# A change to a kernel

A Trainium2 kernel in raw Bass. Each change is traced through the code before it is run; then its result is given, and at the end why.

## The inputs

From the reference program:

~~~python
D_MODEL = 1024
BATCH = 1
SEQ = 512
DEPTH = 1
DEC_BATCH = 1
DEC_SEQ = 32
PAST_LEN = 512
CHUNK = 64
Q_BLOCK = 128
EPS = 1e-6
NEG = -1e30
H_A = 8
DK_A = 64
DV_A = 2 * DK_A
H_B = 8
DK_B = 64
DV_B = 64
N_BUCKETS = 32
MAX_DIST = 128
N_BRANCH = 2
N_KEYS = 128
N_EXPERTS = N_KEYS * N_KEYS
PEER_HEADS = 8
PEER_TOPK = 16
D_QUERY = 256
PEER_BLOCK = 256
QA_W = H_A * 2 * DK_A
KA_W = H_A * 2 * DK_A
VA_W = H_A * DV_A
QB_W = H_B * DK_B
KB_W = H_B * DK_B
VB_W = H_B * DV_B
F_W = H_B
G_W = N_BRANCH * D_MODEL
PROJ_WIDTH = QA_W + KA_W + VA_W + QB_W + KB_W + VB_W + F_W + G_W
kernel_name = "diff_fox_peer_streaming_encoder_step"
_drawn_inputs = setup_inputs
def setup_inputs(seed: int = 0) -> dict:
    key = jax.random.key(seed)
    ks = jax.random.split(key, 26)
    f32 = jnp.float32
    def nrm(k, shape, scale):
        return jax.random.normal(k, shape, f32) * scale
    return {
        "x_prompt": nrm(ks[0], (BATCH, SEQ, D_MODEL), 1.0),
        "x_sample": nrm(ks[1], (DEC_BATCH, DEC_SEQ, D_MODEL), 1.0),
        "cache_a_k": nrm(ks[2], (DEPTH, DEC_BATCH, PAST_LEN, H_A, 2, DK_A), 1.0),
        "cache_a_v": nrm(ks[3], (DEPTH, DEC_BATCH, PAST_LEN, H_A, DV_A), 1.0),
        "cache_b_k": nrm(ks[4], (DEPTH, DEC_BATCH, PAST_LEN, H_B, DK_B), 1.0),
        "cache_b_v": nrm(ks[5], (DEPTH, DEC_BATCH, PAST_LEN, H_B, DV_B), 1.0),
        "cache_b_logf": jax.nn.log_sigmoid(3.0 + nrm(ks[6], (DEPTH, DEC_BATCH, PAST_LEN, H_B), 0.5)),
        "rel_bias": nrm(ks[7], (N_BUCKETS, H_A), 0.5),
        "w_in": nrm(ks[8], (DEPTH, D_MODEL, PROJ_WIDTH), D_MODEL ** -0.5),
        "b_f": 3.0 + nrm(ks[9], (DEPTH, H_B), 0.5),
        "lam_q1": nrm(ks[10], (DEPTH, DK_A), 0.1),
        "lam_k1": nrm(ks[11], (DEPTH, DK_A), 0.1),
        "lam_q2": nrm(ks[12], (DEPTH, DK_A), 0.1),
        "lam_k2": nrm(ks[13], (DEPTH, DK_A), 0.1),
        "subln_g": 1.0 + nrm(ks[14], (DEPTH, DV_A), 0.05),
        "w_pa": nrm(ks[15], (DEPTH, VA_W, D_MODEL), VA_W ** -0.5),
        "w_pb": nrm(ks[16], (DEPTH, VB_W, D_MODEL), VB_W ** -0.5),
        "w_o": nrm(ks[17], (DEPTH, D_MODEL, D_MODEL), D_MODEL ** -0.5),
        "norm1_g": 1.0 + nrm(ks[18], (DEPTH, D_MODEL), 0.05),
        "norm2_g": 1.0 + nrm(ks[19], (DEPTH, D_MODEL), 0.05),
        "peer_wq": nrm(ks[20], (DEPTH, D_MODEL, PEER_HEADS * D_QUERY), D_MODEL ** -0.5),
        "peer_subkeys": nrm(ks[21], (DEPTH, PEER_HEADS, 2, N_KEYS, D_QUERY // 2), (D_QUERY // 2) ** -0.5),
        "peer_u": nrm(ks[22], (DEPTH, N_EXPERTS, D_MODEL), D_MODEL ** -0.5),
        "peer_v": nrm(ks[23], (DEPTH, N_EXPERTS, D_MODEL), PEER_HEADS ** -0.5),
        "final_g": 1.0 + nrm(ks[24], (D_MODEL,), 0.05),
    }
def setup_inputs(seed=0):
    import zlib
    import numpy as np
    out = dict(_drawn_inputs(seed))
    spreads = {}
    factors = {'cache_b_logf': 4.621, 'lam_q1': 6.36}
    for name, (base, spread) in spreads.items():
        noise = np.random.default_rng([zlib.crc32(name.encode()), seed]).standard_normal(out[name].shape)
        drawn = base * np.exp(spread * noise) if base else spread * noise
        out[name] = __import__('jax').numpy.asarray(drawn.astype(out[name].dtype))
    for name, factor in factors.items():
        out[name] = (out[name] * factor).astype(out[name].dtype)
    return out
~~~

## The kernel

This version passes the check below. Parts that the changes do not touch are left out, as marked.

~~~python
import math
from contextlib import ExitStack
import concourse.bass as bass
import numpy as np
from concourse import mybir
F32 = mybir.dt.float32
I32 = mybir.dt.int32
U32 = mybir.dt.uint32
ALU = mybir.AluOpType
ACT = mybir.ActivationFunctionType
AX = mybir.AxisListType
P = 128
D = 1024
KT = D // P
SEQ = 512
DEC = 32
PAST = 512
NTOK = SEQ + DEC
TILES = 5
HEADS = 8
DKA = 64
DVA = 128
# ... lines 23 to 30 left out
SLOTS = HEADS * TOPK
# ... lines 32 to 35 left out
RING = 8
BLOCK = 4
HALF = BLOCK // 2
DIAGS = 9
STAGES = 3
QK_SCALE = DKA ** -0.5
REL = 384
AREA = 5120
QA, KA, VA, QB, KB, VB, FL, GL = 0, 1024, 2048, 3072, 3584, 4096, 4608, 4616
PROJ = [("f", FL, 0)]
PROJ += [("qa", QA + c, c // P) for c in range(0, 1024, CW)]
PROJ += [("qb", QB + c, c // P) for c in range(0, 512, CW)]
Q_CHUNKS = len(PROJ)
PROJ += [("g", GL + c, c // P) for c in range(0, 2048, CW)]
PROJ += [("ka", KA + c, c // P) for c in range(0, 1024, CW)]
PROJ += [("kb", KB + c, c // P) for c in range(0, 512, CW)]
PROJ += [("va", VA + c, c) for c in range(0, 1024, CW)]
PROJ += [("vb", VB + c, c) for c in range(0, 512, CW)]
CHUNKS = len(PROJ)
GROUPS = [(0,), (1, 2, 3, 4)]
# ... lines 56 to 61 stand in the diff
    return P * (t + 1) if t < TILES - 1 else NTOK
STEPS = [[v] for v in range(8)] + [[v, v + 1] for v in range(8, 16, 2)]
ATTEND, NORM_O, TURN_O = 1, 1 + len(STEPS) + 2, 2 + len(STEPS) + 2
YPROJ = TURN_O + 1
OPROJ = YPROJ + 4
NORM_X = OPROJ + 4
TURN_X = NORM_X + 1
QPROJ = TURN_X + 1
SCORE = QPROJ + 8
TOP = SCORE + 1
PIECES = TOP + 11
def score_tasks(v):
    return (2 * v, 2 * v + 1) if v < 8 else (v + 8,)
def weight_items(event):
    what, i, p = event
    if what == "project":
        return [("z", p - 1) if p else ("f", 0)]
    if what != "front":
        return []
# ... lines 81 to 87 left out
def weight_of(event):
# ... lines 89 to 91 left out
    if p == 0:
        return 12.0 if i == TILES - 1 else 4.0
    if ATTEND <= p < NORM_O:
# ... lines 95 to 100 left out
def wait_of(p):
    if ATTEND <= p < NORM_O or p >= TOP:
# ... lines 103 to 113 left out
    return out
def make_plan():
    plan = [("norm_h", 0, 0), ("turn_h", 0, 0), ("lambdas", 0, 0)]
    for i in range(HEADS):
        plan += [("project", 0, i), ("toeplitz", i, 0)]
    norms = [("bias", 0, 0)]
    for t in range(1, TILES):
        norms += [("norm_h", t, 0)] + ([("load_x", t + 1, 0)] if t + 1 < TILES else []) + [("turn_h", t, 0)]
    chunks = [("project", 0, i) for i in range(HEADS, CHUNKS)]
    for n, part in enumerate(spread(chunks, lambda e: 1.0, len(norms))):
        plan += part + [norms[n]]
    fronts = [("front", 0, p) for p in range(PIECES)]
    early = CHUNKS - LATER
    total, done, n = sum(wait_of(p) for p in range(PIECES)), 0.0, 0
    for event in fronts:
        plan.append(event)
        done += wait_of(event[2])
        while n < early and (event is fronts[-1] or n < early * done / total):
            plan.append(("project", 1, n))
# ... lines 133 to 140 stand in the diff
                plan.append(("finish", t - 1, 0))
            plan += parts[b] if b < len(parts) else []
        if t == TILES - 2:
            plan += [("pack", t + 1, 0), ("finish", t, 0)]
    plan += [("experts", TILES - 1, b) for b in range(SLOTS // 4 // HALF)]
    return plan + [("finish", TILES - 1, 0)]
def cols_of_group(g):
    return sum(rows_of(t) for t in GROUPS[g])
def units_of(g, i):
    kind = PROJ[i][0]
    if kind == "f":
        return [(0,)]
    if kind in ("va", "vb"):
        return [GROUPS[g][j:j + 2] for j in range(0, len(GROUPS[g]), 2)]
    return [(0, 1)] if 2 * cols_of_group(g) <= 512 else [(0,), (1,)]
UNITS, SAVES = {}, {}
_n = _m = 0
for _g in range(len(GROUPS)):
    for _i in range(CHUNKS):
# ... lines 160 to 172 left out
def beside():
    out, stage, at = {}, "attend", None
    last = max(n for n, event in enumerate(PLAN) if event[0] == "front")
    for n, (what, i, p) in enumerate(PLAN):
        if what == "experts":
            at = (i, p)
            out[at] = stage if n < last else "nothing"
        elif at and what == "project":
            out[at] = stage = "project"
        elif at and what == "front":
            stage = "attend" if p < NORM_O else "route" if p >= TOP else "project"
            if p in (NORM_O, TURN_O, NORM_X, TURN_X):
                stage = "turn"
            out[at] = stage
            if p == PIECES - 1:
                stage = "nothing"
    return out
ON_VECTOR = {"project": (0, 1, 2, 3, 4, 5, 6, 7), "attend": (1, 3, 6), "route": (), "turn": (), "nothing": (1, 4, 6)}
def adder_counts():
    counts, out, stage = {"tensor": 0, "vector": 0}, [], beside()
    for s in range(SLOTS * (TILES - 1) + SLOTS // 4):
# ... lines 194 to 197 left out
ADDERS = adder_counts()
# ... lines 199 to 226 left out
class FrontArea:
    def __init__(self, M):
# ... lines 229 to 241 left out
        self.cand = M[:, 3072:5120].rearrange("p (h a b) -> p h a b", h=HEADS, a=TOPK)
# ... lines 243 to 246 left out
        self.top2 = M[:, 2816:2944].rearrange("p (h s) -> p h s", h=HEADS)
# ... lines 248 to 251 left out
def build(nc, d):
    with ExitStack() as ctx:
        def sb(name, shape, dt=F32):
            return ctx.enter_context(nc.sbuf_tensor(name, shape, dt))
# ... lines 256 to 258 left out
            return ctx.enter_context(nc.psum_tensor(name, [P, n], F32))
        ring_all = sb("ring", [P, RING * 2 * D])
        ring = ring_all[:, :].rearrange("p (r n) -> p r n", r=RING)
        qT = sb("qT", [P, 12, P])
        qaT, qbT = qT[:, 0:8, :], qT[:, 8:12, :]
        kaT = sb("kaT", [P, 8, NTOK])
        kbT = sb("kbT", [P, 4, NTOK])
        va = sb("va", [P, TILES, HEADS * DVA])
        vb = sb("vb", [P, TILES, HEADS * DVB])
        wbuf = sb("wbuf", [P, WBUFS, KT, CW])
        bias = sb("bias", [P, HEADS, 2 * P])
        x2 = sb("x2", [P, D])
        xb = sb("xb", [P, 2, D])
        spread_g = sb("spread_g", [P, 2, P])
        ident = sb("ident", [P, P])
        causal = sb("causal", [P, P])
        sel32 = sb("sel32", [P, DEC])
        iota16 = sb("iota16", [P, TOPK])
        colg1 = sb("colg1", [P, KT])
        colsub = sb("colsub", [P, 1])
# ... lines 279 to 291 stand in the diff
        dots = sb("dots", [P, RING])
        gel = sb("gel", [P, RING])
        gelw = sb("gelw", [P, RING])
        diag = sb("diag", [P, DIAGS, P])
        nmax = sb("nmax", [P, 24])
        rsum = sb("rsum", [P, 24])
        rinv = sb("rinv", [P, 24])
        coef = sb("coef", [P, 8])
        sst = sb("sst", [P, 16])
        sstat = sb("sstat", [P, 16])
        newton = sb("newton", [P, 8])
        F = sb("F", [P, AREA])
        flog = F[0:16, 2560:2560 + NTOK]
        ones16 = F[0:16, 3136:3136 + NTOK]
        cscan = F[0:16, 3712:3712 + NTOK]
        rbb = ring_all[0:N_BUCKETS, 0:1024].rearrange("p (h q) -> p h q", h=HEADS)
        rb = ring_all[0:N_BUCKETS, 1024:1032]
        hot = ring_all[0:N_BUCKETS, 1056:1056 + REL]
        toep = ring_all[:, 1536:2304].rearrange("p (b n) -> p b n", b=2)
        lamw = ring_all[:, 2304:2304 + 4 * DKA]
# ... lines 312 to 326 left out
        ps = [ps_all[:, 0:512], ps_all[:, 512:1024]]
# ... lines 328 to 334 left out
        x_landed = [sem(f"x_landed{t}") for t in range(TILES)]
# ... lines 336 to 368 left out
        scored = sem("scored")
# ... lines 370 to 398 left out
        staged = [sem(f"staged{i}") for i in range(STAGES)]
        slot_free = sem("slot_free")
        row_landed = [sem(f"row_landed{r}") for r in range(RING)]
        seeded = sem("seeded")
# ... lines 403 to 412 left out
        y_ready = sem("y_ready")
        summed = sem("summed")
# ... lines 415 to 417 left out
        skew = nc.dram_tensor("skew", (HEADS, P * (REL + 1)), F32, kind="Internal").ap()
        zT = nc.dram_tensor("zT", (1536 + 2 * D, NTOK), F32, kind="Internal").ap()
# ... lines 420 to 435 left out
        def score_bank(t, n):
            if t == TILES - 1:
                return (ps_all, pz_all)[n % 2]
            return banks(t)[n % 4]
        def score_banks(t):
            return 4 if t < TILES - 1 else 2
        def wait_saved(engine, g, chunks=CHUNKS):
# ... lines 443 to 447 left out
        def _(sp):
# ... lines 449 to 458 left out
            def save_kv():
# ... lines 460 to 462 left out
                sp.dma_start(d["o_va"][0:SEQ, :].rearrange("(k p) n -> p k n", p=P), va[:, 0:4, :]).then_inc(kv_saved, 16)
                sp.dma_start(d["o_va"][SEQ:NTOK, :], va[0:DEC, 4, :]).then_inc(kv_saved, 16)
                sp.dma_start(d["o_vb"][0:SEQ, :].rearrange("(k p) n -> p k n", p=P), vb[:, 0:4, :]).then_inc(kv_saved, 16)
                sp.dma_start(d["o_vb"][SEQ:NTOK, :], vb[0:DEC, 4, :]).then_inc(kv_saved, 16)
            last_z = max(n for n, (kind, piece) in enumerate(WEIGHTS) if kind == "z")
            for n, (kind, piece) in enumerate(WEIGHTS):
                if n == last_z + 1:
                    save_kv()
                if n == WBUFS:
                    sp.dma_start(va[64:96, TILES - 1, :], d["norm2_g"].broadcast_to([32, D])).then_inc(rows_landed, 16)
                    sp.dma_start(va[96:128, TILES - 1, :], d["final_g"].rearrange("(o n) -> o n", o=1).broadcast_to([32, D])
# ... lines 474 to 480 left out
        def _(pool):
            nc.gpsimd.memset(ident[:, :], 0.0).then_inc(zeroed, 1)
            nc.gpsimd.memset(causal[:, :], 0.0).then_inc(zeroed, 1)
# ... lines 484 to 491 left out
            nc.gpsimd.affine_select(out=ident[:, :], in_=ident[:, :], compare_op=ALU.not_equal, fill=1.0,
                                    base=0, pattern=[[-1, P]], channel_multiplier=1).then_inc(consts, 1)
            nc.gpsimd.affine_select(out=causal[:, :], in_=causal[:, :], compare_op=ALU.is_ge, fill=NEG,
# ... lines 495 to 500 left out
            def gather(k, a, slot, waits):
# ... lines 502 to 505 left out
                pool.indirect_dma_start(
                    out=ring[:, slot, :], out_offset=None, in_=d["uv"],
                    in_offset=bass.IndirectOffsetOnAxis(ap=stage[:, a, k:k + 1], axis=0),
                ).then_inc(row_landed[slot], 16)
            def experts(t, b, h):
                s0 = SLOTS * t + BLOCK * b
                q = s0 // BLOCK
                a = q % STAGES
                if b == 0 and h == 0:
# ... lines 515 to 517 left out
                    if t == TILES - 1:
                        pool.wait_ge(packed, 16 * 9)
                if h == 0:
                    if q >= STAGES:
                        pool.wait_ge(dotted, s0 - BLOCK * (STAGES - 1))
                    nc.gpsimd.tensor_copy(stage[:, a, :], idx[:, t % 2, BLOCK * b:BLOCK * b + BLOCK]
                                          ).then_inc(staged[a], 1)
                    pool.wait_ge(staged[a], q // STAGES + 1)
                for k in range(HALF * h, HALF * h + HALF):
                    s = s0 + k
                    waits = []
                    if s >= RING:
                        who, count = ADDERS[s - RING]
                        waits = [(dotted, s - RING + 1), (adders[who], count)]
                    gather(k, a, s % RING, waits)
# ... lines 533 to 536 left out
        def _(act):
# ... lines 538 to 559 left out
            def load_bias(_, __):
                for saved in skew_saved:
                    act.wait_ge(saved, 16 * (HEADS // 2))
                for h in range(HEADS):
# ... lines 564 to 572 left out
            def norm_h(t, _):
# ... lines 574 to 577 left out
                rms_sum(x2[0:r, :], xin[0:r, t % 2, :], r, t)
# ... lines 579 to 589 left out
            def project(g, i):
                n = cols_of_group(g)
                kind, col, f0 = PROJ[i]
                for m, unit in enumerate(units_of(g, i)):
# ... lines 594 to 603 left out
                    elif kind in ("va", "vb"):
                        dst = va if kind == "va" else vb
# ... lines 606 to 609 left out
                    else:
# ... lines 611 to 615 left out
                        else:
                            b, turn = (SAVES[g, i] + m) % ZSTAGES, (SAVES[g, i] + m) // ZSTAGES
                            if turn:
                                act.wait_ge(z_saved[b], 16 * turn)
# ... lines 620 to 637 left out
            def load_past_logf():
                act.wait_ge(route_ready, TILES - 1)
                for r in range(2):
                    act.dma_start(flog[8 * r:8 * r + 8, 0:PAST], d["clfT"]).then_inc(clogf_landed, 16)
            def load_cache():
                act.wait_ge(pv_done, 16 * (TILES - 1))
# ... lines 644 to 646 left out
                act.dma_start(va[:, 0:4, :], d["cva"].rearrange("(k p) n -> p k n", p=P)).then_inc(cache_landed, 16)
                act.dma_start(vb[:, 0:4, :], d["cvb"].rearrange("(k p) n -> p k n", p=P)).then_inc(cache_landed, 16)
            def attend(t, s):
                nq, nk = rows_of(t), keys_of(t)
                for u in STEPS[s - 1] if 1 <= s <= len(STEPS) else ():
# ... lines 652 to 654 left out
                    full = nk // P
                    if nk % P:
                        nc.scalar.activation(fa(t).aT[0:nk % P, u % 2, full * nq:full * nq + nq],
                                             pt[0:nk % P, full * nq:full * nq + nq], ACT.Copy
# ... lines 659 to 661 left out
                for v in STEPS[s] if s < len(STEPS) else ():
                    for n in score_tasks(v):
# ... lines 664 to 667 left out
                        nc.scalar.activation(fa(t).prob[0:nq, n % 4, 0:nk], score_bank(t, n)[0:nq, 0:nk], ACT.Exp,
# ... lines 669 to 680 left out
            def front(t, p):
                nq = rows_of(t)
                if p == 0:
# ... lines 684 to 688 left out
                    if t == TILES - 1:
                        load_past_logf()
                elif ATTEND <= p < NORM_O:
                    attend(t, p - ATTEND)
# ... lines 693 to 695 left out
                elif p == TURN_O:
# ... lines 697 to 704 left out
                    if 1 <= t < TILES - 1:
                        load_q(t + 1)
                    if t == TILES - 2:
                        load_cache()
                elif p == NORM_X:
# ... lines 710 to 712 left out
                    rms_sum(xb[0:nq, t % 2, :], x2[0:nq, :], nq, 0)
# ... lines 714 to 730 left out
                elif p == PIECES - 1:
# ... lines 732 to 735 left out
            def pack_sample():
                t = TILES - 1
# ... lines 738 to 744 left out
            def gelu(slot, count):
                act.wait_ge(dotted, count)
                nc.scalar.activation(gel[:, slot:slot + 1], dots[:, slot:slot + 1], ACT.Gelu).then_inc(gelued, 1)
            def make_diag(t, s):
                slot, j, n = s % RING, s % SLOTS, ADDERS[s][1]
                made = MAKERS[s][1]
                act.wait_ge(gelued, s + 1)
                nc.scalar.activation(gelw[:, slot:slot + 1], gel[:, slot:slot + 1], ACT.Copy,
# ... lines 753 to 756 left out
                nc.scalar.activation(diag[:, (n - 1) % DIAGS, :], ident[:, :], ACT.Copy,
                                     scale=gelw[:, slot:slot + 1]).then_inc(diag_scaled, 1)
            def experts(t, b, h):
                s0 = SLOTS * t + BLOCK * b + HALF * h
                for s in range(s0, s0 + HALF):
                    gelu(s % RING, s + 1)
# ... lines 763 to 765 left out
            def finish(t):
                nq = rows_of(t)
                act.wait_ge(summed, t + 1)
# ... lines 769 to 771 left out
                act.wait_ge(y_ready, t + 1)
# ... lines 773 to 776 left out
            act_stages = {"toeplitz": toeplitz, "bias": load_bias, "lambdas": lambdas, "load_x": load_x, "norm_h": norm_h, "turn_h": turn_h, "project": project, "front": front}
# ... lines 778 to 788 left out
            act.wait_ge(y_saved, 16 * TILES)
        @block.tensor
        def _(pe):
# ... lines 792 to 798 left out
            def spread_row(nq, row):
                for c, bank in enumerate((pt, po)):
                    last = nc.tensor.matmul(bank[0:nq, 0:512], spread_g[64:128, row, 0:nq],
                                            va[64:128, TILES - 1, c * 512:(c + 1) * 512], start=True, stop=True)
# ... lines 803 to 811 left out
            def turn_h(t, _):
                r = rows_of(t)
                pe.wait_ge(x_normed, t + 1)
                if t:
                    pe.wait_ge(toep_copied, HEADS)
                    pe.wait_ge(h_stored, 8 * t)
                for half, bank in enumerate((pt, po)):
                    for k in range(4):
                        f = 4 * half + k
                        last = nc.tensor.transpose(bank[:, k * r:(k + 1) * r], xin[0:r, t % 2, f * P:(f + 1) * P],
                                                   ident[0:r, 0:r])
                    last.then_inc(h_turned, 1)
            def project(g, i):
# ... lines 825 to 829 left out
                for m, unit in enumerate(units_of(g, i)):
# ... lines 831 to 834 left out
                    for j, x in enumerate(unit):
                        for k in range(KT):
                            if kind in ("va", "vb"):
                                r = rows_of(x)
                                out, left, right = bank[0:r, j * CW:(j + 1) * CW], hT[g][:, k, h_cols(x)], wb[:, k, :]
                            else:
                                w = 16 if kind == "f" else P
                                left = wb.rearrange("p k c -> p (k c)")[:, 16 * k:16 * k + 16] if kind == "f" else wb[:, k, x * P:x * P + w]
                                out, right = bank[0:w, j * n:(j + 1) * n], hT[g][:, k, :]
                            last = nc.tensor.matmul(out, left, right, start=(k == 0), stop=(k == KT - 1))
                    last.then_inc(z_mm, 1)
                pe.wait_ge(z_mm, UNITS[g, i + 1] if i + 1 < CHUNKS else UNITS[g, CHUNKS])
                pe.sem_inc(w_used, 1)
            def attend(t, step_):
                nq, nk = rows_of(t), keys_of(t)
                cols = slice(0, nq)
                bank = min(nk, 512)
                if step_ == 0:
                    if t:
                        pe.wait_ge(sc_stored, 4 * t)
                    pe.wait_ge(z_stored, UNITS[group_of(t), CHUNKS])
                    pe.wait_ge(h_stored, 8 * TILES)
                    pe.wait_ge(bias_ready, 1)
                    pe.wait_ge(q_landed, 16 * (t + 1))
# ... lines 859 to 866 stand in the diff
                        pe.wait_ge(exped, 24 * t + n - back + 1)
                    s = score_bank(t, n)
                    if n < 16:
                        h, m = n // 2, n % 2
                        half = slice(64 * m, 64 * m + 64)
                        q, kk = qaT[half, h, cols], kaT[half, h, :]
                    else:
                        h = n - 16
                        half = slice(64 * (h % 2), 64 * (h % 2) + 64)
                        q, kk = qbT[half, h // 2, cols], kbT[half, h // 2, :]
                    nc.tensor.matmul(s[0:nq, 0:bank], q, kk[:, 0:bank], start=True, stop=False)
                    if nk > 512:
                        nc.tensor.matmul(s[0:nq, 512:nk], q, kk[:, 512:nk], start=True, stop=False)
                    if n < 16:
                        if t == 0:
                            last = nc.tensor.matmul(s[0:nq, 0:P], ident[0:nq, 0:nq], bias[0:nq, h, P:2 * P],
                                                    start=False, stop=True)
                        elif nk > 512:
                            nc.tensor.matmul(s[0:nq, 512 - P:512], ident[0:nq, 0:nq], bias[0:nq, h, 0:P],
                                             start=False, stop=True)
                            last = nc.tensor.matmul(s[0:nq, 512:nk], ident[0:nq, 0:nq], bias[0:nq, h, P:P + nk - 512],
                                                    start=False, stop=True)
                        else:
                            last = nc.tensor.matmul(s[0:nq, nk - 2 * P:nk], ident[0:nq, 0:nq], bias[0:nq, h, :],
                                                    start=False, stop=True)
                    else:
                        fq = foxq[:, h, 0:nq]
                        nc.tensor.matmul(s[0:nq, 0:bank], fq, ckey[:, 0:bank], start=False, stop=nk > 512)
                        if nk > 512:
                            nc.tensor.matmul(s[0:nq, 512:nk], fq, ckey[:, 512:nk], start=False, stop=False)
                        last = nc.tensor.matmul(s[0:nq, nk - nq:nk], ident[0:nq, 0:nq], causal[0:nq, 0:nq],
                                                start=False, stop=True)
                    last.then_inc(scored, 1)
                tiles = [(j, min(P, nk - P * j)) for j in range((nk + P - 1) // P)]
                def turn(u):
                    if u < 8:
                        pe.wait_ge(merged_maps, 8 * t + u + 1)
                        p = fa(t).prob[:, (2 * u) % 4, :]
                    else:
                        pe.wait_ge(exped, 24 * t + u + 8 + 1)
                        p = fa(t).prob[:, (u + 8) % 4, :]
                    if u >= 1:
                        pe.wait_ge(turn_stored, 16 * t + u)
                        if nk % P:
                            pe.wait_ge(tail_stored, u)
                    for j, w in tiles:
                        last = nc.tensor.transpose(pt[0:w, j * nq:(j + 1) * nq], p[0:nq, j * P:j * P + w],
                                                   ident[0:nq, 0:nq])
                    last.then_inc(turned, 1)
                def pv(u, second):
                    pe.wait_ge(turn_stored, 16 * t + u + 1)
                    if nk % P:
                        pe.wait_ge(tail_stored, u + 1)
                    if u >= 1 and not second:
                        pe.wait_ge(o_stored, 16 * t + u)
                    dv = DVA if u < 8 else DVB
                    o0 = DVB if second else 0
                    for j, w in tiles:
                        v_ = va[0:w, j, u * DVA:(u + 1) * DVA] if u < 8 else vb[0:w, j, (u - 8) * DVB:(u - 7) * DVB]
# ... lines 926 to 931 stand in the diff
                        for n in score_tasks(v):
                            scores(n)
                coming = step_ + ahead
                todo = [n for v in (STEPS[coming] if coming < len(STEPS) else []) for n in score_tasks(v)]
                before = STEPS[step_ - 1] if 1 <= step_ <= len(STEPS) else []
                for i in range(max(len(todo), len(before))):
                    if i < len(todo):
                        scores(todo[i])
                    if i < len(before):
                        turn(before[i])
                for i in range(len(before)):
                    pv(before[i], i == 1)
            def streamed(t):
                return P
            def turn_o(t, j):
                nq = rows_of(t)
                dst = po if j == 1 else pt
                for k in range(4):
                    src = fa(t).ob[0:nq, k * P:(k + 1) * P] if j == 0 else fa(t).oa[0:nq, (4 * j - 4 + k) * P:(4 * j - 3 + k) * P]
                    last = nc.tensor.transpose(dst[:, k * nq:(k + 1) * nq], src, ident[0:nq, 0:nq])
                last.then_inc(o_turned, 1)
            def front(t, p):
                nq = rows_of(t)
                if ATTEND <= p < NORM_O:
                    attend(t, p - ATTEND)
# ... lines 957 to 999 left out
                elif p == TURN_X:
# ... lines 1001 to 1003 left out
                    for half, bank in enumerate((pt, po)):
                        for k in range(4):
                            f = 4 * half + k
                            last = nc.tensor.transpose(bank[:, k * nq:(k + 1) * nq],
                                                       xb[0:nq, t % 2, f * P:(f + 1) * P], ident[0:nq, 0:nq])
# ... lines 1009 to 1034 left out
            def seed(t):
# ... lines 1036 to 1040 left out
                for c in range(2):
                    last = nc.tensor.matmul(acc[0:nq, c * 512:(c + 1) * 512], ident[0:nq, 0:nq],
                                            x2[0:nq, c * 512:(c + 1) * 512], start=True, stop=False,
                                            skip_group_check=True)
                last.then_inc(seeded, 1)
            def add_v(t, slot, parity, maker, count):
                nq = rows_of(t)
                pe.wait_ge(diag_scaled if maker == "scalar" else coef_set, count)
                for c in range(2):
                    last = nc.tensor.matmul(acc[0:nq, c * 512:(c + 1) * 512], diag[:, parity, 0:nq],
                                            ring[:, slot, D + c * 512:D + (c + 1) * 512],
                                            start=False, stop=False, skip_group_check=True)
                last.then_inc(v_added, 1)
            def close(t):
                nq = rows_of(t)
                pick = ident if t < TILES - 1 else sel32
# ... lines 1057 to 1061 left out
                last.then_inc(summed, 1)
                coming = min(t + 1, TILES - 1)
                pe.wait_ge(xbT_stored, 2 * coming + 2)
                spread_row(nq, 1).then_inc(gf_spread, 1)
            def experts(t, b, h):
                for k in range(HALF * h, HALF * h + HALF):
                    s = SLOTS * t + BLOCK * b + k
                    who, n = ADDERS[s]
                    if who == "tensor":
                        add_v(t, s % RING, (n - 1) % DIAGS, *MAKERS[s])
                if b == slots_of(t) // BLOCK - 1 and h:
                    close(t)
            pe_stages = {"toeplitz": toeplitz, "turn_h": turn_h, "project": project, "front": front}
            held = None
            for what, t, p in PLAN:
                if what in ("experts", "finish") and held and not (what == "finish" and t < TILES - 1):
# ... lines 1078 to 1086 left out
        def _(dve):
# ... lines 1088 to 1110 left out
            nc.vector.tensor_copy(rbb, rb.rearrange("p (h o) -> p h o", o=1).broadcast_to([N_BUCKETS, HEADS, P])
# ... lines 1112 to 1124 left out
            def mask_bias(_, __):
                dve.wait_ge(bias_landed, 16 * HEADS)
                nc.vector.memset(bias[0:CHUNK, :, 2 * P - CHUNK:2 * P], NEG).then_inc(bias_ready, 1)
            def decay_operands(n, src, k0, nq, q0, c0):
                step(nc.vector.tensor_scalar(ckey[:, k0:k0 + n], src, decay[:, 0:1], decay[:, 1:2],
# ... lines 1130 to 1143 left out
                    prompt = min(n, SEQ - c0)
                    if g:
                        dve.wait_ge(logf_saved, 16 * g)
                    step(nc.vector.memset(ones_g[:, 0:n], 1.0))
                    dve.wait_ge(z_stored, UNITS[g, 1])
                    step(nc.vector.tensor_scalar(fx[:, 0:n], fx[:, 0:n], 0.0, None, ALU.min))
                    nc.vector.tensor_tensor(flog_g[:, 0:n], fx[:, 0:n], fe[:, 0:n], ALU.subtract).then_inc(flog_ready, 1)
                    dve.wait_ge(flog_ready, g + 1)
                    if prompt < n:
                        step(nc.vector.tensor_copy(lfs[:, :], flog_g[:, prompt:n]))
                    step(nc.vector.tensor_tensor_scan(cscan_g[:, 0:prompt], ones_g[:, 0:prompt], flog_g[:, 0:prompt],
                                                      carry[:, 0:1] if g else 0.0, ALU.mult, ALU.add))
                    step(nc.vector.tensor_copy(carry[:, :], cscan_g[:, prompt - 1:prompt]))
                    decay_operands(prompt, cscan_g[:, 0:prompt], c0, prompt, 0, c0)
            def open_attention(t):
                nq = rows_of(t)
                if t == TILES - 1:
                    step(nc.vector.memset(ones16, 1.0))
                    dve.wait_ge(clogf_landed, 32)
# ... lines 1163 to 1170 stand in the diff
            def attend(t, s):
                nq, nk = rows_of(t), keys_of(t)
                if s == 0:
                    open_attention(t)
                for u in STEPS[s - 1] if 1 <= s <= len(STEPS) else ():
                    if u < 8:
                        dve.wait_ge(exped, 24 * t + 2 * u + 2)
                        step(nc.vector.reciprocal(rinv[0:nq, 2 * u:2 * u + 2], rsum[0:nq, 2 * u:2 * u + 2]))
                        step(nc.vector.tensor_scalar(coef[0:nq, u:u + 1], rinv[0:nq, 2 * u + 1:2 * u + 2],
                                                     rsum[0:nq, 2 * u:2 * u + 1], neglam[0:nq, :], ALU.mult, ALU.mult))
                        p0, p1 = fa(t).prob[0:nq, (2 * u) % 4, 0:nk], fa(t).prob[0:nq, (2 * u + 1) % 4, 0:nk]
                        nc.vector.scalar_tensor_tensor(p0, p1, coef[0:nq, u:u + 1], p0, ALU.mult, ALU.add
                                                       ).then_inc(merged_maps, 1)
                    else:
                        dve.wait_ge(exped, 24 * t + u + 9)
                        step(nc.vector.reciprocal(rinv[0:nq, u + 8:u + 9], rsum[0:nq, u + 8:u + 9]))
                for i, u in enumerate(STEPS[s - 2] if s >= 2 else ()):
                    dve.wait_ge(pv_done, 16 * t + STEPS[s - 2][-1] + 1)
                    dv = DVA if u < 8 else DVB
                    dst = fa(t).oa[0:nq, u * DVA:(u + 1) * DVA] if u < 8 else fa(t).ob[0:nq, (u - 8) * DVB:(u - 7) * DVB]
                    r = 2 * u if u < 8 else u + 8
                    nc.vector.tensor_scalar(dst, po[0:nq, DVB * i:DVB * i + dv], rinv[0:nq, r:r + 1],
                                            None, ALU.mult).then_inc(o_stored, 1)
                for v in STEPS[s] if s < len(STEPS) else ():
                    for n in score_tasks(v):
                        dve.wait_ge(scored, 24 * t + n + 1)
                        nc.vector.tensor_reduce(nmax[0:nq, n:n + 1], score_bank(t, n)[0:nq, 0:nk], AX.X, ALU.max,
                                                negate=True).then_inc(maxed, 1)
            def merge(t, c):
                nq = rows_of(t)
                if c == 0:
                    dve.wait_ge(gates_landed, 16 * (t + 1))
                for f in (2 * c, 2 * c + 1):
                    dve.wait_ge(y_mm, 8 * t + f + 1)
                    step(nc.vector.tensor_tensor(fa(t).mT[:, f, 0:nq], banks(t)[f % 4][:, 0:nq], fa(t).gates[:, f, 0:nq], ALU.mult))
                    step(nc.vector.tensor_tensor(fa(t).ybg[:, 0:nq], banks(t)[f % 4][:, P:P + nq], fa(t).gates[:, 8 + f, 0:nq],
                                                 ALU.mult))
                    nc.vector.tensor_tensor(fa(t).mT[:, f, 0:nq], fa(t).mT[:, f, 0:nq], fa(t).ybg[:, 0:nq], ALU.add
                                            ).then_inc(m_stored, 1)
                    dve.wait_ge(m_stored, 8 * t + f + 1)
# ... lines 1211 to 1216 stand in the diff
            def max8(vals, src, count, half):
                for j in range(count):
                    last = nc.vector.max(vals(j)[:, 8 * half:8 * half + 8], src(j))
                step(last)
            def index8(vals, index, src, count, half):
                for j in range(count):
                    last = nc.vector.max_index(index(j)[:, 8 * half:8 * half + 8], vals(j)[:, 8 * half:8 * half + 8],
                                               src(j))
                step(last)
            def strike8(vals, src, count):
                for j in range(count):
                    last = nc.vector.match_replace(src(j), vals(j)[:, 0:8], src(j), -3.0e38)
                step(last)
            def top(t, i):
                nq = rows_of(t)
                par = t % 2
                v1, i1, s1_ = (lambda j: fa(t).top1[0:nq, j, :]), (lambda j: fa(t).ix1[0:nq, j, :]), (lambda j: fa(t).sc[0:nq, j, :])
                flat = fa(t).cand.rearrange("p h a b -> p h (a b)")
                pos = fa(t).pos2.rearrange("p (h s) -> p h s", h=HEADS)
# ... lines 1236 to 1248 left out
                elif i == 5:
                    s4 = fa(t).top1[0:nq].rearrange("p (h b) s -> p h b s", b=2)
                    s1 = s4[:, :, 0, :].rearrange("p h (s o) -> p h s o", o=1).broadcast_to([nq, HEADS, TOPK, TOPK])
                    s2 = s4[:, :, 1, :].rearrange("p h (o s) -> p h o s", o=1).broadcast_to([nq, HEADS, TOPK, TOPK])
                    step(nc.vector.tensor_tensor(fa(t).cand[0:nq], s1, s2, ALU.add))
                    max8(v2, s2_, HEADS, 0)
                elif i == 6:
                    index8(v2, i2, s2_, HEADS, 0)
                    strike8(v2, s2_, HEADS)
                elif i == 7:
                    max8(v2, s2_, HEADS, 1)
                    index8(v2, i2, s2_, HEADS, 1)
                    nc.vector.tensor_tensor(fa(t).cand[0:nq, :, 0, :], fa(t).top2[0:nq], fa(t).top2[0:nq, :, 0:1]
                                            .broadcast_to([nq, HEADS, TOPK]), ALU.subtract).then_inc(g_shift, 1)
                elif i in (8, 9):
# ... lines 1264 to 1273 left out
                    oh = fa(t).onehot[0:nq].rearrange("p (h s) a -> p h s a", h=HEADS)
                    keys = i4[:, :, b, :].rearrange("p h (o a) -> p h o a", o=1).broadcast_to([nq, HEADS, TOPK, TOPK])
                    step(nc.vector.tensor_tensor(oh, oh, keys, ALU.mult))
                    step(nc.vector.tensor_reduce(fa(t).e12[0:nq, b, :], fa(t).onehot[0:nq], AX.X, ALU.add))
                else:
# ... lines 1279 to 1285 left out
                    nc.vector.tensor_tensor(gw[0:nq, par, :].rearrange("p (h s) -> p h s", h=HEADS), gexp,
                                            sstat[0:nq, 0:8].rearrange("p (h o) -> p h o", o=1)
                                            .broadcast_to([nq, HEADS, TOPK]), ALU.mult).then_inc(route_ready, 1)
            def front(t, p):
                nq = rows_of(t)
                if ATTEND <= p < NORM_O:
                    attend(t, p - ATTEND)
                elif p == NORM_O:
                    dve.wait_ge(o_stored, 16 * t + 16)
                    step(nc.vector.tensor_tensor(fa(t).sq[0:nq, :], fa(t).oa[0:nq, :], fa(t).oa[0:nq, :], ALU.mult))
                    step(nc.vector.tensor_reduce(sst[0:nq, 0:8], fa(t).sq[0:nq, :].rearrange("p (h e) -> p h e", h=HEADS),
                                                 AX.X, ALU.add))
                    rms_mean(nq, 0, 8, DVA, from_act=False)
                elif p == TURN_O:
                    rms_invert(nq, 0, 8)
                    oa_h = fa(t).oa[0:nq, :].rearrange("p (h e) -> p h e", h=HEADS)
                    nc.vector.tensor_tensor(oa_h, oa_h, sstat[0:nq, 0:8].rearrange("p (h o) -> p h o", o=1)
                                            .broadcast_to([nq, HEADS, DVA]), ALU.mult).then_inc(oa_normed, 1)
# ... lines 1304 to 1311 left out
                elif p == TURN_X:
                    rms_invert(nq, 0, 1)
                    dve.wait_ge(x2_stored, 4 * t + 4)
                    dve.wait_ge(g2_spread, t + 1)
                    for c, bank in enumerate((pt, po)):
                        cc = slice(c * 512, (c + 1) * 512)
                        last = nc.vector.scalar_tensor_tensor(xb[0:nq, t % 2, cc], x2[0:nq, cc], sstat[0:nq, 0:1],
                                                              bank[0:nq, 0:512], ALU.mult, ALU.mult)
                    last.then_inc(xb_ready, 1)
                elif p >= TOP:
                    top(t, p - TOP)
            def dot(t, slot, landed):
                dve.wait_ge(row_landed[slot], landed)
                u = ring[:, slot, 0:D]
                nc.vector.tensor_tensor_reduce(out=u, in0=u, in1=xb[:, t % 2, :], scale=1.0, scalar=0.0,
                                               op0=ALU.mult, op1=ALU.add, accum_out=dots[:, slot:slot + 1]
                                               ).then_inc(dotted, 1)
            def weigh(t, slot, parity, g, gelus, adds):
                nq = rows_of(t)
                if adds is not None:
                    dve.wait_ge(v_added, adds)
                dve.wait_ge(gelued, gelus)
# ... lines 1334 to 1346 stand in the diff
                    last = nc.vector.scalar_tensor_tensor(vsum[:, :], v, c, vsum[:, :], ALU.mult, ALU.add)
                last.then_inc(v_added_dve, 1)
            def half_block(t, q, h, j, more):
                def at(count, per_turn):
                    return count if more is None else more * per_turn + count
                def weight(k):
                    if more is None:
                        return gw[:, t % 2, j + k:j + k + 1]
                    return gw[:, t % 2, bass.ds(more * (BLOCK * STAGES) + (j + k), 1)]
                for k in range(HALF * h, HALF * h + HALF):
                    s = BLOCK * q + k
                    dot(t, s % RING, at(16 * (s // RING + 1), 16 * (BLOCK * STAGES // RING)))
                for k in range(HALF * h, HALF * h + HALF):
                    s = BLOCK * q + k
                    who, n = ADDERS[s]
                    if who == "tensor" and MAKERS[s][0] == "vector":
# ... lines 1363 to 1377 stand in the diff
                rms_mean(nq, 8, 9, D)
                rms_invert(nq, 8, 9)
                dve.wait_ge(summed, t + 1)
                nc.vector.tensor_scalar(xb[0:nq, t % 2, :], acc[0:nq, :], sstat[0:nq, 8:9], None, ALU.mult
                                        ).then_inc(acc_read, 1)
                dve.wait_ge(acc_read, t + 1)
                dve.wait_ge(gf_spread, t + 1)
                for c, bank in enumerate((pt, po)):
                    cc = slice(c * 512, (c + 1) * 512)
                    last = nc.vector.tensor_tensor(xb[0:nq, t % 2, cc], xb[0:nq, t % 2, cc], bank[0:nq, 0:512], ALU.mult)
                last.then_inc(y_ready, 1)
            dve_stages = {"lambdas": lambdas, "bias": mask_bias, "norm_h": norm_h, "turn_h": turn_h, "project": project, "front": front}
            for what, t, p in PLAN:
                if what == "experts":
                    experts(t, p // 2, p % 2)
                elif what in dve_stages:
                    dve_stages[what](t, p)
                elif what == "finish":
                    finish(t)
_OUTS = [("o_y", (NTOK, D)), ("o_kaT", (1024, NTOK)), ("o_kbT", (512, NTOK)), ("o_va", (NTOK, 1024)),
         ("o_vb", (NTOK, 512)), ("o_lfT", (HEADS, NTOK))]
def kernel(**inputs):
# ... lines 1400 to 1430 left out
    y, kaT, kbT, va, vb, lfT = (r[name] for name, _ in _OUTS)
    p, s = slice(0, SEQ), slice(SEQ, NTOK)
    def pick(arr, w, shape):
        return np.ascontiguousarray(arr[w].reshape((1, 1) + (w.stop - w.start,) + shape))
    return (y[p].reshape(1, SEQ, D), y[s].reshape(1, DEC, D),
            pick(kaT.T, p, (8, 2, 64)), pick(va, p, (8, 128)), pick(kbT.T, p, (8, 64)), pick(vb, p, (8, 64)),
            pick(lfT.T, p, (8,)),
            pick(kaT.T, s, (8, 2, 64)), pick(va, s, (8, 128)), pick(kbT.T, s, (8, 64)), pick(vb, s, (8, 64)),
            pick(lfT.T, s, (8,)))
~~~

## The check

Each version is built for the chip and then run in the instruction-level simulator with its race detector on. The run must end, and the outputs must be finite and agree with the reference within bounds. A version can fail by a data race, a semaphore race, a deadlock, NaN or inf, wrong values, a read of memory that it has not written, or a refusal by the build. The simulator fills memory that was never written with NaN and refuses most reads of bytes that still belong to an earlier tile. The race detector takes semaphore waits and drains, with what follows from them, as order. Queue order serves between TensorE's matmuls and transposes, except in the row-tile case below; on another engine it does not order a compute instruction's write after an earlier compute instruction's read, whatever the distance. It also counts as data races, when nothing orders them, two engines on one PSUM bank and 32-partition quadrant, reads included; two matmuls from different row tiles of one tiling mode into one bank and quadrant; and two Pool instructions in which different Q7 cores both read or both write the same 16 partitions, the cores being counted from each operand's start partition. A wait on an engine's compute instruction covers its earlier compute instructions. Most reads of SBUF or PSUM bytes last written under another tensor's name are refused, padding included.

## Change 1, to the kernel above

~~~diff
--- before.py
+++ after.py
@@ -56,6 +56,7 @@
 LATER = 17
 ZSTAGES = 4
 FINISHED = 4
+OPENED = 2
 def rows_of(t):
     return P if t < TILES - 1 else DEC
 def keys_of(t):
@@ -133,8 +134,10 @@
             n += 1
     for t in range(TILES - 1):
         ahead = [("project", 1, n) for n in range(early, CHUNKS)] if t == 0 else []
-        ahead += [("front", t + 1, p) for p in range(PIECES)]
+        ahead += [("front", t + 1, p) for p in range(OPENED if t else 0, PIECES)]
         parts = spread(ahead, weight_of, SLOTS // HALF - FINISHED)
+        if t + 2 < TILES:
+            parts += [[], [("front", t + 2, 0)], [("front", t + 2, ATTEND)], []]
         for b in range(SLOTS // HALF):
             plan.append(("experts", t, b))
             if t and b == 0:
@@ -279,13 +282,13 @@
         lams = sb("lams", [P, 8])
         decay = sb("decay", [16, 12])
         bfcol = sb("bfcol", [16, 1])
-        ckey = sb("ckey", [16, NTOK])
+        ckey = sb("ckey", [48, NTOK])[32:48, :]
         cqry = sb("cqry", [16, NTOK])
         carry = sb("carry", [16, 1])
         vsum = sb("vsum", [P, D])
         coefd = sb("coefd", [P, STAGES])
         lfs = sb("lfs", [16, DEC])
-        foxq = x2[0:16, :].rearrange("p (h q) -> p h q", h=HEADS)
+        foxq = va[32:48, TILES - 1, :].rearrange("p (h q) -> p h q", h=HEADS)
         idx = sb("idx", [P, 2, SLOTS], I32)
         stage = sb("stage", [P, STAGES, BLOCK], I32)
         gw = sb("gw", [P, 2, SLOTS])
@@ -859,8 +862,6 @@
                     if t == TILES - 1:
                         pe.wait_ge(cache_landed, 64)
                     pe.wait_ge(foxq_ready, t + 1)
-                    if t >= 2:
-                        pe.wait_ge(y_ready, t - 1)
                 def scores(n):
                     back = score_banks(t)
                     if n >= back:
@@ -926,6 +927,8 @@
                         last = nc.tensor.matmul(po[0:nq, o0:o0 + dv], fa(t).aT[0:w, u % 2, j * nq:(j + 1) * nq], v_,
                                                 start=(j == 0), stop=(j == len(tiles) - 1))
                     last.then_inc(pv_done, 1)
+                if step_ == 1 and t >= 2:
+                    pe.wait_ge(y_ready, t - 1)
                 ahead = score_banks(t) == 4
                 if step_ == 0 and ahead:
                     for v in STEPS[0]:
@@ -1163,8 +1166,6 @@
                     step(nc.vector.tensor_copy(flog[:, PAST:NTOK], lfs[:, :]))
                     step(nc.vector.tensor_tensor_scan(cscan, ones16, flog, 0.0, ALU.mult, ALU.add))
                     decay_operands(NTOK, cscan, 0, DEC, PAST, PAST)
-                if t:
-                    dve.wait_ge(seeded, t)
                 cq = cqry[:, tile_cols(t)].rearrange("p (o q) -> p o q", o=1).broadcast_to([16, HEADS, nq])
                 pick = decay[:, 4:12].rearrange("p (h o) -> p h o", o=1).broadcast_to([16, HEADS, nq])
                 nc.vector.tensor_tensor(foxq[:, :, 0:nq], cq, pick, ALU.mult).then_inc(foxq_ready, 1)
@@ -1211,6 +1212,8 @@
             def add_x(t, c):
                 nq = rows_of(t)
                 dve.wait_ge(o_mm, 4 * t + c + 1)
+                if t and c == 0:
+                    dve.wait_ge(seeded, t)
                 cc = slice(c * CW, (c + 1) * CW)
                 nc.vector.tensor_tensor(x2[0:nq, cc], banks(t)[c][0:nq, 0:CW], xb[0:nq, t % 2, cc], ALU.add
                                         ).then_inc(x2_stored, 1)
@@ -1334,13 +1337,15 @@
                 pick = ident if t < TILES - 1 else sel32
                 nc.vector.tensor_scalar(diag[:, parity, 0:nq], pick[:, 0:nq], gel[:, slot:slot + 1], g,
                                         ALU.mult, ALU.mult).then_inc(coef_set, 1)
-            def add_v(slot, turn, g, gelus, coefs, adds):
+            def add_v(t, slot, turn, g, gelus, coefs, adds):
                 dve.wait_ge(gelued, gelus)
                 c = coefd[:, turn:turn + 1]
                 nc.vector.tensor_scalar(c, gel[:, slot:slot + 1], g, None, ALU.mult).then_inc(coefd_set, 1)
                 dve.wait_ge(coefd_set, coefs)
                 v = ring[:, slot, D:2 * D]
                 if adds is None:
+                    if t:
+                        dve.wait_ge(summed, t)
                     last = nc.vector.tensor_scalar(vsum[:, :], v, c, None, ALU.mult)
                 else:
                     dve.wait_ge(v_added_dve, adds)
@@ -1363,15 +1368,13 @@
                         weigh(t, s % RING, (n - 1) % DIAGS, weight(k), at(s + 1, BLOCK * STAGES),
                               at(n - DIAGS, (BLOCK - 1) * STAGES) if n > DIAGS else None)
                     elif who == "vector":
-                        add_v(s % RING, n % STAGES, weight(k), at(s + 1, BLOCK * STAGES), at(n, STAGES),
+                        add_v(t, s % RING, n % STAGES, weight(k), at(s + 1, BLOCK * STAGES), at(n, STAGES),
                               None if n == v_adds("vector", SLOTS * t) + 1 else at(n - 1, STAGES))
             def experts(t, b, h):
                 if b == 0 and h == 0:
                     dve.wait_ge(route_ready, t + 1)
                     if t == TILES - 1:
                         dve.wait_ge(packed, 16 * 9)
-                    if t:
-                        dve.wait_ge(summed, t)
                 half_block(t, SLOTS * t // BLOCK + b, h, BLOCK * b, None)
             def finish(t):
                 nq = rows_of(t)
~~~

### Trace

1. The hunks in order.
 - `OPENED = 2`: a plan constant.
 - `make_plan`: for `t >= 1` the fronts of tile t+1 start at piece 2. Pieces 0 and `ATTEND` of tile t+2 go into the last blocks of `experts(t)`.
 - `ckey` becomes partitions 32:48 of a [48, NTOK] tensor. `foxq` leaves `x2[0:16]` for `va[32:48, 4, :]`.
 - PE attend: the `y_ready >= t-1` wait leaves step 0 and enters step 1, before that step's scores and turns.
 - DVE `open_attention`: the `seeded >= t` wait is removed. `add_x` gains it at c == 0.
 - DVE `add_v` takes t, and its first vector add of a tile waits `summed >= t`. The same wait leaves `experts`.

2. Plan, by hand. `SLOTS` is 128 and `HALF` 2, so there are 64 blocks; spread fills 60 parts and four more follow. At t = 0, front 1 runs whole, then `("front", 2, 0)` falls at b = 61 and `("front", 2, 1)` at b = 62. At t = 1, front 2 resumes at piece 2 and front 3 opens at the end. At t = 2, front 3 resumes and front 4 opens. At t = 3, front 4 resumes at piece 2 and nothing is added. Each piece occurs once and in order. `ATTEND` is 1, so `OPENED` = 2 skips exactly pieces 0 and 1.

3. Does opening tile 4 early make a circular wait? ACT `load_past_logf` waits `route_ready >= 4`. Tiles 0 to 3 are routed once front 3 is done, by b = 59 of `experts(2)`, ahead of b = 61. `load_cache` is issued at `TURN_O` of tile 3, earlier still, so `cache_landed >= 64` can be met. `foxq_ready >= 5` follows from DVE's opening. These close. ACT's own piece 0 has lines 684 to 688 left out; what they wait for or load is not decided here.

4. Does the moved `y_ready` wait leave a reader of `pt`/`po` exposed? For tile 2 it is `y_ready >= 1`, the finish of tile 0. Step 0 issues only score matmuls into `score_bank(2, n)`. The first `turn`, which writes `pt`, and the first `pv`, which writes `po`, both stand in step 1; the wait precedes both. The definition of `banks(t)` is left out. For tile 4 the score banks are `ps_all` and `pz_all`. The finish reads `acc`, `pt` and `po`. In the plan, step 1 of tile 2 comes after `("finish", 0, 0)`, placed at b = 0 of `experts(1)`, so the wait is satisfiable.

5. `x2` and `seeded`. `foxq` no longer lies in `x2`, so its write need not wait for the seed's read. The first `x2` write of a tile by DVE is `add_x(t, 0)`, with `dve.wait_ge(seeded, t)` ahead of it. `seeded` reaches t when seeds 0 to t-1 have read `x2`. Closed by that line.

6. `vsum` and `summed`. The first vector add of a tile overwrites `vsum`; close(t-1) reads it. The branch `if adds is None` waits `summed >= t` before that overwrite. Later adds wait `v_added_dve`, which follows from the first. Closed.

7. Who else touches `va[32:48, 4, :]`? The gains are at 64:96 and 96:128 of that tile. Sample values are read and saved at 0:DEC, which is 0:32. `load_cache` writes `va[:, 0:4, :]`. `spread_row` reads 64:128. For j = 4 at the sample tile, `pv` reads `va[0:w, 4, ...]` with w = 32. None reach 32:48. DVE writes `foxq` under the name `va` before PE reads it through `foxq_ready`. Its next rewrite, for tile t+1, follows DVE's waits on `scored` for all 24 scores of tile t. No data race on these bytes.

8. Operand legality. `foxq` and `ckey` both start at partition 32, so the K = 16 matmul has matching partitions. The DVE inputs `cqry` and `decay` both start at partition 0; only the output moves to 32. The two-input quadrant hang does not apply.

9. Row tiles. With K = 16 at partition 32, the fox matmul moves from row tile 0 to row tile 32 of the 32-row mode; the Trainium skill's TensorE page takes the row tile from where the operands start in SBUF. What shares its bank? For a prompt tile, q/kk has K = 64, another mode, and the causal matmul has K = nq = 128, another mode again. Those differ in mode from K = 16, so the clause about one mode does not reach them.

10. Sample tile, t = 4: nq = 32, nk = 544, n = 16, s = `ps_all`. The sequence has no wait inside:
 - q·kk, K = 64, into s[0:32, 0:512], then s[0:32, 512:544].
 - `matmul(s[0:nq, 0:bank], fq, ckey[:, 0:bank])`, K = 16, row tile 32, first bank.
 - `matmul(s[0:nq, 512:nk], fq, ckey[:, 512:nk])`, K = 16, row tile 32, M = 32, second bank, quadrant 0.
 - `matmul(s[0:nq, nk - nq:nk], ident[0:nq, 0:nq], causal[0:nq, 0:nq])`, K = 32 at partitions 0:32, row tile 0, M = 32, columns 512:544, the same bank and quadrant.
 
 The last two have the same 32×32 mode and different row tiles. Formerly both were in row tile 0, ordered by the queue.

11. Does anything order them? Only `last.then_inc(scored, 1)` follows the pair; no PE wait stands between. The PSUM page of the Trainium skill says two TensorE writes from different row tiles of one mode into one bank and quadrant collide, and the check grants no queue order across such row tiles. The same pair occurs for all eight fox heads of tile 4. For n < 16 the bias uses K = 32 beside K = 64, different modes, so those are clear.

12. Weighing. Steps 5 to 7 close the moved `seeded` and `summed` waits and the bytes. Step 3 leaves one hidden spot in ACT's piece 0, where a stall is possible but not shown. The certain fault is step 10: at tile 4's fox scores, a row-tile-32 matmul and a row-tile-0 matmul write one PSUM bank and quadrant unordered. The forecast is a data race of the PSUM kind.

Verdict before the run: it fails with a data race (chance of passing: 8 in 100).

### Result

The version failed with a data race.

~~~text
PsumBankConflict: PSUM bank conflict (core 0): PE WRITE(ps) and the earlier PE WRITE(ps) both use PSUM bank 1, partitions 0-31, and nothing orders them: the earlier instruction is PE instruction #3268 and engine PE is only synchronized with PE instructions through #3253. PSUM collision: two Tensor Engine matmuls from different row tiles (stationary operands at SBUF partitions 32 and 0, tiling mode 32x32) write the same PSUM bank quadrant (partitions 0-31 and 0-31) without ordering. The PE array runs different row tiles of one tiling mode concurrently; on trn2 this is NRT error 1004 (PSUM_COLLISION) at 4 or more fp32 columns per matmul and silently wrong sums at 1-2 columns.
Prior Instruction I-11864 :  PE Matmult out=[dt.float32@ps_set+512:[[1024, 32], [1, 32]]] in=[dt.float32@ckey_set+17920:[[544, 16], [1, 32]], dt.float32@va_set+167936:[[5120, 16], [1, 32]]] start_tensor_calc=False stop_tensor_calc=False tile_size=(32, 32) tile_position=(32, 0) 
Current Instruction I-11865 :  PE Matmult out=[dt.float32@ps_set+512:[[1024, 32], [1, 32]]] in=[dt.float32@causal_set:[[128, 32], [1, 32]], dt.float32@ident_set:[[128, 32], [1, 32]]] start_tensor_calc=False stop_tensor_calc=True tile_size=(32, 32) tile_position=(0, 0)  update:S[scored]++1
~~~

## Trying a fix

Step 10 found it. Prior I-11864 is the `ckey` and `foxq` matmul into columns 512:544 at tile position (32, 0); current I-11865 is the `causal` matmul at (0, 0). Synchronization reaches only #3253, short of #3268. Sharing one row tile restores queue order.

~~~diff
--- before.py
+++ after.py
@@ -896,5 +896,7 @@
                         if nk > 512:
                             nc.tensor.matmul(s[0:nq, 512:nk], fq, ckey[:, 512:nk], start=False, stop=False)
-                        last = nc.tensor.matmul(s[0:nq, nk - nq:nk], ident[0:nq, 0:nq], causal[0:nq, 0:nq],
+                        r0 = 32 if nq < P else 0
+                        rr = slice(r0, r0 + nq)
+                        last = nc.tensor.matmul(s[0:nq, nk - nq:nk], ident[rr, rr], causal[rr, rr],
                                                 start=False, stop=True)
                     last.then_inc(scored, 1)
~~~

At tile 4 the causal matmul reads rows and columns 32:64, so both matmuls sit in row tile 32 and queue order serves. The diagonal block of `ident` is again an identity, and that of `causal` likely equals block 0:32, since its mask is affine. Prompt tiles keep 0:128. No wait or storage is added. The main remaining risk is a stall or race from opening fronts early, in ACT's left-out piece 0. Chance of passing: 77 in 100.

The patched version passed the check.

The run confirms that putting the causal matmul in row tile 32 clears the data race and keeps the values within bounds; the patched version was not run on a chip. That block 32:64 of `causal` equals block 0:32 rested on left-out lines. The patch cures the fault: queue order serves again, no wait is added and the early opening stays. A semaphore increment on the `ckey` and `foxq` matmul, with a PE wait for it before the `causal` matmul, would also order them.

## Why change 1 failed

Queue order serves between TensorE's matmuls and transposes, except across row tiles of one tiling mode in one PSUM bank and quadrant. The check states this, and the PSUM page of the Trainium skill gives the collision of two row tiles of one mode in one bank and quadrant. Before the change `ckey` and `foxq` started at partition 0, so both matmuls were in row tile 0. A chip would be harmed: the collision error is measured at 4 or more fp32 columns, and here there are 32.

The trace in hindsight. Steps 10 and 11 decided it and hold: the shared mode, bank and quadrant in two row tiles, and no wait between the pair.

The plan counts (64 blocks, 60 parts, `b = 61` and `b = 62`) and the modes in step 9 recount correctly.

Step 6 rests on left-out lines of `close` for the read of `vsum`. Steps 3 and 4 name their own gaps: ACT's piece 0 and `banks(t)`. The patched version keeps the early opening and the moved waits, so its pass settles for the checker the doubt about a stall in step 3. No second fault showed.

To carry over. When a matmul operand moves to another start partition, recompute K, M and the row tile of every matmul that writes the same PSUM bank and quadrant with no wait between. Do so for the smallest tile too, where a short K can put two of them in one tiling mode.
